# A change to a kernel

A Trainium2 kernel in raw Bass. Each change is traced through the code before it is run; then its result is given, and at the end why.

## The inputs

From the reference program:

~~~python
D_MODEL = 1024
BATCH = 1
SEQ = 512
DEPTH = 2
N_EVEN = (DEPTH + 1) // 2
N_ODD = DEPTH // 2
ALPHA = (2 * DEPTH) ** 0.25
BETA = (8 * DEPTH) ** -0.25
LN_EPS = 1e-5
MLSTM_HEADS = 4
RET_HEADS = 4
HEAD_DIM = D_MODEL // 8
MLSTM_W = MLSTM_HEADS * HEAD_DIM
RET_W = RET_HEADS * HEAD_DIM
CHUNK = 128
CONV_WIDTH = 4
IN0_SPLITS = (MLSTM_W, 2 * MLSTM_W, 3 * MLSTM_W, 4 * MLSTM_W,
              4 * MLSTM_W + MLSTM_HEADS, 4 * MLSTM_W + 2 * MLSTM_HEADS,
              4 * MLSTM_W + 2 * MLSTM_HEADS + RET_W,
              4 * MLSTM_W + 2 * MLSTM_HEADS + 2 * RET_W,
              4 * MLSTM_W + 2 * MLSTM_HEADS + 3 * RET_W)
IN0_COLS = 4 * MLSTM_W + 2 * MLSTM_HEADS + 4 * RET_W
DIL_HEADS = 8
DIL_DH = D_MODEL // 16
DIL_W = DIL_HEADS * DIL_DH
DIL_CONFIGS = ((128, 1), (512, 4), (2048, 16))
IN1_COLS = len(DIL_CONFIGS) * 3 * DIL_W
N_EXPERTS = 32
N_GROUPS = 4
EXPERTS_PER_GROUP = N_EXPERTS // N_GROUPS
TOP_K = 2
D_EXPERT = D_MODEL // 4
MOE_BLOCK = 128
def setup_inputs(seed: int = 0) -> dict:
    key = jax.random.key(seed)
    ks = jax.random.split(key, 18)
    f32 = jnp.float32
    def nrm(k, shape, scale):
        return jax.random.normal(k, shape, f32) * scale
    return {
        "x": nrm(ks[0], (BATCH, SEQ, D_MODEL), 1.0),
        "w_in_even": nrm(ks[1], (N_EVEN, D_MODEL, IN0_COLS), D_MODEL ** -0.5),
        "i_bias": nrm(ks[2], (N_EVEN, MLSTM_HEADS), 0.1),
        "f_bias": jnp.linspace(3.0, 6.0, MLSTM_HEADS)[None] + nrm(ks[3], (N_EVEN, MLSTM_HEADS), 0.1),
        "conv_w": nrm(ks[4], (N_EVEN, CONV_WIDTH, 2 * MLSTM_W), CONV_WIDTH ** -0.5),
        "conv_b": nrm(ks[5], (N_EVEN, 2 * MLSTM_W), 0.02),
        "mlstm_norm_g": 1.0 + nrm(ks[6], (N_EVEN, MLSTM_W), 0.02),
        "ret_norm_g": 1.0 + nrm(ks[7], (N_EVEN, RET_W), 0.02),
        "w_out_even": nrm(ks[8], (N_EVEN, MLSTM_W + RET_W, D_MODEL), (MLSTM_W + RET_W) ** -0.5 * BETA),
        "w_in_odd": nrm(ks[9], (N_ODD, D_MODEL, IN1_COLS), D_MODEL ** -0.5),
        "w_out_odd": nrm(ks[10], (N_ODD, DIL_W, D_MODEL), DIL_W ** -0.5 * BETA),
        "router_w": nrm(ks[11], (D_MODEL, N_EXPERTS), D_MODEL ** -0.5),
        "router_bias": nrm(ks[12], (N_EXPERTS,), 0.01),
        "w_gate": nrm(ks[13], (DEPTH, N_EXPERTS, D_MODEL, D_EXPERT), D_MODEL ** -0.5),
        "w_up": nrm(ks[14], (DEPTH, N_EXPERTS, D_MODEL, D_EXPERT), D_MODEL ** -0.5),
        "w_down": nrm(ks[15], (DEPTH, N_EXPERTS, D_EXPERT, D_MODEL), D_EXPERT ** -0.5 * BETA),
        "ln_g": 1.0 + nrm(ks[16], (DEPTH, 2, D_MODEL), 0.02),
        "ln_b": nrm(ks[17], (DEPTH, 2, D_MODEL), 0.02),
    }
def setup_inputs(seed=0):
    import zlib
    import numpy as np
    out = dict(_drawn_inputs(seed))
    spreads = {}
    factors = {'i_bias': 200.0, 'conv_b': 3.12, 'ret_norm_g': 3.468}
    for name, (base, spread) in spreads.items():
        noise = np.random.default_rng([zlib.crc32(name.encode()), seed]).standard_normal(out[name].shape)
        drawn = base * np.exp(spread * noise) if base else spread * noise
        out[name] = __import__('jax').numpy.asarray(drawn.astype(out[name].dtype))
    for name, factor in factors.items():
        out[name] = (out[name] * factor).astype(out[name].dtype)
    return out
~~~

## The kernel

This version passes the check below. Parts that the changes do not touch are left out, as marked.

~~~python
import concourse.bass as bass
from concourse import mybir
from contextlib import ExitStack, contextmanager
class Count:
    def __init__(self, eng, name="count"):
        self.eng, self.reg = eng, eng.alloc_register(name)
    def wait(self, sem, value, met):
        self.eng.reg_mov(self.reg, value)
        value = self.eng.snap(self.reg)
        self.eng.wait_ge(met, 1)
        self.eng.wait_ge(sem, value)
class Order:
    def __init__(self, eng, sem, count=None):
        self.eng, self.sem, self.n, self.loop = eng, sem, 0, None
        self.count = count or Count(eng)
    def __call__(self, ins, plain=False):
        self.n += 1
        ins.then_inc(self.sem, 1)
        value = self.n if self.loop is None else self.loop + self.n
        if plain:
            self.count.wait(self.sem, value, self.sem)
        else:
            self.eng.wait_ge(self.sem, value)
    @contextmanager
    def rolled(self, i, per_iter, iters):
        start = self.n
        self.loop, self.n = i * per_iter + start, 0
        yield
        assert self.n == per_iter, f"{self.n} links per iteration, not {per_iter}"
        self.loop, self.n = None, start + per_iter * iters
def trunk(nc, x, w_in_even, i_bias, f_bias, conv_w, conv_b, mlstm_norm_g, ret_norm_g, w_out_even,
# ... lines 32 to 34 left out
    ALU, ACT, AX = mybir.AluOpType, mybir.ActivationFunctionType, mybir.AxisListType
    ds = bass.ds
    P = 128
    T, D = x.shape[1], x.shape[2]
    NT, KT = T // P, D // P
    HD = D // 8
    NH = 4
    VW = HD + 1
    DH = D // 16
    E, EG = w_gate.shape[1], 8
    F = w_gate.shape[3]
    B = 64
    NBLK = 48
    NPAIR = NBLK // 2
    NCOL = NPAIR + 4
    EMPTY = 4096
    ALPHA = 4.0 ** 0.25
    EPS = 1e-5
    BIG = 1e30
    C = 512
    SCALE = HD ** -0.5
    OFF = (0, 512, 896, 1152)
    IN_QR = 4 * NH * HD + 2 * NH
    GATE0 = 4 * NH * HD
    LOG_GAMMA = [-0.03174869831458027, -0.01574835696813892, -0.007843177461025893, -0.003913899321136329]
    SLOPES = [2.0 ** -(h + 1) for h in range(8)]
    ctx = ExitStack()
    with ctx:
        KB = 1024
        BASE = 20 * KB
        class Zone:
            def __init__(self, start, size):
                self.at, self.end = start, start + size
            def take(self, name, shape, dt):
                n = 1
                for s in shape[1:]:
                    n *= s
                n *= 2 if dt == bf16 else 4
                t = nc.alloc_sbuf_tensor_at(name, shape, dt, offset=self.at)
                self.at += (n + 31) // 32 * 32
                assert self.at <= self.end, name
                return t
        const = Zone(BASE, 18 * KB)
        ident = const.take("ident", [P, P], f32)
        dist = const.take("dist", [P, T], f32)
        mask = const.take("mask", [P, P], f32)
        near = const.take("near", [P, 2, 256], f32)
        before = const.take("before", [P, P], bf16)
# ... lines 83 to 103 left out
        XZ = BASE + 34 * KB
# ... lines 105 to 123 left out
        R = BASE + 66 * KB
# ... lines 125 to 212 left out
        bank = [ctx.enter_context(nc.psum_tensor(f"bank{i}", [P, 512], f32)) for i in range(8)]
        y_rows = [nc.dram_tensor(f"y_rows{i}", [2 * T, D], f32).ap() for i in range(2)]
        SR = 8 * DH + 16
        far = nc.dram_tensor("far_rows", [T, SR], f32).ap()
        def sem(name):
            return ctx.enter_context(nc.semaphore(name))
        x_in, gate_in, cw_in, gb_in, gn_in, rw_in = (sem(s) for s in
            ("x_in", "gate_in", "cw_in", "gb_in", "gn_in", "rw_in"))
# ... lines 221 to 238 left out
        mbd_ready, o_read, yn_ready, y_done = (sem(s) for s in
            ("masked_m_ready", "heads_out_read", "head_normed", "y_done"))
        ln_nmr, ln_norm, ln_scaled = (sem(s) for s in ("ln_coeffs", "ln_normed", "ln_scaled"))
        ln_out = [sem("ln_out_even_tiles"), sem("ln_out_odd_tiles")]
        hi_ready, lo_ready = sem("h_hi_ready"), sem("h_lo_ready")
# ... lines 244 to 272 left out
        def unit_src(w, row0, col):
            return w[row0:row0 + 4 * P, col].rearrange("(k p) c -> p k c", p=P)
        def perm(ap):
            return ap.rearrange("p (j a) -> p a j", a=4)
        def wait_ln(eng, n, t):
            eng.wait_ge(ln_out[t % 2], 2 * n + t // 2 + 1)
        def mlstm_out(par, t):
            return bank[6 + par][:, t * VW:(t + 1) * VW] if t < 3 else bank[3 * par + 2][:, 256:256 + VW]
        block = ctx.enter_context(nc.Block())
        @block.sync
        def _(sp):
            sp.dma_start(h[:, :, :], x[0].rearrange("(t p) d -> p t d", p=P)).then_inc(x_in, 16)
            def load_unit(u, slot, w, row0, col):
                sp.wait_ge(w_lo, u + 1)
                sp.dma_start(raw[slot][:, :, :], unit_src(w, row0, col)).then_inc(raw_in[slot], 16)
            def load_ln(n):
                for t in (2, 3) if n else ():
                    wait_ln(sp, n - 1, t)
                for i, w in enumerate((ln_g, ln_b)):
                    sp.dma_start(lngb[:, i, :], w[n // 2, n % 2:n % 2 + 1, :].to_broadcast([P, D]))\
                      .then_inc(ln_in, 16)
            def load_gate_up(l, par, experts, done):
                for b, e in enumerate(experts):
                    for i, w in enumerate((w_gate, w_up)):
                        sp.dma_start(wgu[:, par, b, i, :, :].rearrange("p k f -> p (k f)"),
                                     w[l][ds(e, 1)].rearrange("a (p k) f -> p (a k f)", p=P)).then_inc(done, 16)
            def load_down(l, par, experts, done):
                for b, e in enumerate(experts):
                    sp.dma_start(wd[:, par, b, :, :].rearrange("p k n -> p (k n)"),
                                 w_down[l][ds(e, 1)].rearrange("a (p k) n -> p (a k n)", p=P)).then_inc(done, 16)
            def early_down(l):
                for par in range(2):
                    load_down(l, par, (2 * par, 2 * par + 1), wd_in[l][par])
            def early_gate_up(l):
                for par in range(2):
                    load_gate_up(l, par, (2 * par, 2 * par + 1), wgu_in[l][par])
# ... lines 309 to 312 left out
                def block_experts(j):
                    return [sp.value_load(be[0:1, ds(j + b, 1)], min_val=0, max_val=E - 1) for b in range(2)]
# ... lines 315 to 332 left out
            def load_y(l):
                sp.wait_ge(moe_done[l], 1)
                for t in range(NT):
                    sp.dma_start(y2[t][:, :], y_rows[l][2 * t * P:2 * (t + 1) * P, :]
                                 .rearrange("(p c) d -> p (c d)", c=2)).then_inc(y2_in[t], 16)
# ... lines 338 to 388 left out
        def _(pool):
            link = Order(pool, pool_o)
            column_reg = pool.alloc_register("column")
            def column(value):
                pool.reg_mov(column_reg, value)
                return pool.snap(column_reg, min_val=0, max_val=NCOL - 1)
            pool.memset(wif_hi[:, :, :].bitcast(f32), 0.0)
            pool.memset(wif_lo[:, :, :].bitcast(f32), 0.0).then_inc(gate_zero, 1)
            for t in (ident, mask):
                pool.memset(t[:, :], 0.0)
            pool.memset(before[:, :], 1.0)
# ... lines 400 to 408 left out
            for i in range(8):
                pool.memset(nslope[:, i:i + 1], -SLOPES[i])
                pool.memset(thr[:, i:i + 1], float(B * i))
            exact = dict(allow_small_or_imprecise_dtypes=True)
            pool.iota(dist[:, :], pattern=[[1, T]], base=0, channel_multiplier=-1, **exact)
            pool.iota(row128[:, :], pattern=[[1, P]], base=0, channel_multiplier=0, **exact)
            link(pool.iota(dst_of[:, :, :], pattern=[[1, 2], [2 * P, NT]], base=-EMPTY,
                           channel_multiplier=2, **exact))
            pool.affine_select(out=ident[:, :], in_=ident[:, :], compare_op=ALU.not_equal, fill=1.0,
                               base=0, pattern=[[-1, P]], channel_multiplier=1)
            pool.affine_select(out=mask[:, :], in_=mask[:, :], compare_op=ALU.is_ge, fill=BIG,
# ... lines 420 to 422 left out
            pool.affine_select(out=sel4[:, :, :], in_=sel4[:, :, :], compare_op=ALU.not_equal, fill=1.0,
                               base=0, pattern=[[-1, NH], [0, P]], channel_multiplier=1)
            pool.affine_select(out=dist[:, :], in_=dist[:, :], compare_op=ALU.is_ge, fill=BIG,
                               base=0, pattern=[[1, T]], channel_multiplier=-1)
            link(pool.iota(near[:, 0, :], pattern=[[-1, 256]], base=P, channel_multiplier=1, **exact))
# ... lines 428 to 446 left out
                def tap(m, n):
                    return cw[:, ds(i, 1), m:m + 1].rearrange("p a b -> p (a b)").to_broadcast([P, n])
# ... lines 449 to 460 left out
            def masked_m(pair):
                for par in range(2):
                    n = 2 * pair + par
                    if pair == 3:
                        pool.wait_ge(d_ready, n - 1)
                    pool.tensor_tensor(
                        mbd[par][:, :, :], mb[:, n - NH, :].rearrange("p (j t) -> p j t", t=P),
                        mask[:, None, :].to_broadcast([P, NT, P]), ALU.add).then_inc(mbd_ready, 1)
            def head_gain(pair):
                for par in range(2):
                    n = 2 * pair + par
                    pool.wait_ge(yn_ready, n + 1)
                    hd, branch = n % NH, 1 - n // NH
                    dst = og[:, branch, :, hd * HD:(hd + 1) * HD]
                    other = dst if branch else gn[:, 0:1, hd * HD:(hd + 1) * HD].to_broadcast([P, NT, HD])
                    pool.tensor_tensor(dst, hm[par][:, :, :], other, ALU.mult).then_inc(y_done, 1)
            pool.wait_ge(mb_sb, 2)
# ... lines 478 to 483 left out
            def ln_shift(n):
                pool.wait_ge(ln_in, 32 * (n + 1))
                for t in (0, 2):
                    pool.wait_ge(ln_scaled, 2 * n + t // 2 + 1)
                    pool.tensor_tensor(h[:, t, :], h[:, t, :], lngb[:, 1, :], ALU.add).then_inc(ln_out[0], 1)
            def dispatch(l):
                def scatter(par, rows_of):
                    pool.indirect_dma_start(
                        out=y_rows[l], out_offset=bass.IndirectOffsetOnAxis(ap=sidx[par][:, 0:1], axis=0),
                        in_=rows_of, in_offset=None,
                        bounds_check=2 * T - 1, oob_is_err=False).then_inc(y_out[l][par], 16)
# ... lines 495 to 507 left out
                with pool.Fori(0, iters) as it, moved.rolled(it, 2, 0):
                    for par in range(2):
# ... lines 510 to 512 left out
                        link.count.wait(y_out[l][par], 16 * it + 16, consts)
                        moved(pool.tensor_copy(sidx[par][:, :], td[:, ds(col, 1)]), plain=True)
                        scatter(par, yt[par][:, :])
                for par in range(2):
# ... lines 517 to 524 left out
            def stage_q(hp, par, first=False):
                rr = slice(64 * par, 64 * par + 64)
                ins = None if first else pool.tensor_copy(qz[par][rr, :, :], q3[rr, :, ds(hp, 1), :].rearrange("p g a t -> p (g a) t"))
                if not first:
                    ins.then_inc(qz_ready, 1)
                if isinstance(hp, int):
                    pool.wait_ge(qz_ready, 2 * hp + par + 1)
                else:
                    link.count.wait(qz_ready, 2 * hp + (par + 1), consts)
                pool.tensor_tensor(bh[par][:, :, :], near[:, :, :],
                                   nslope[:, None, ds(2 * hp + par, 1)].to_broadcast([P, 2, 256]), ALU.mult)\
                    .then_inc(bh_ready, 1)
            stage_q(0, 0, first=True)
            pool.wait_ge(bh_ready, 1)
            stage_q(0, 1)
# ... lines 540 to 554 left out
        def _(act):
# ... lines 556 to 570 left out
            def split_xt(base, tiles):
                for k in tiles:
                    act.wait_ge(xt_ps, base + k + 1)
                    act.activation(xt_hi[:, k, :], bank[k][:, :], ACT.Copy).then_inc(xt_h, 1)
            def split_unit(u, slot):
                act.wait_ge(raw_in[slot], u * 8 + (16 - 8 * slot) if not isinstance(u, int)
                            else 16 * (u // 2 + 1))
                act.wait_ge(unit_done, u + 1)
                act.activation(wh[slot][:, :, :], raw[slot][:, :, :], ACT.Copy).then_inc(w_hi, 1)
            def evacuate(c, dsts, scale=1.0):
                act.wait_ge(unit_done, 2 * c + 4)
                for dst, src in dsts:
                    ins = act.activation(dst, src, ACT.Copy, scale=scale)
                ins.then_inc(ev_a, 1)
# ... lines 585 to 594 left out
            with act.Fori(0, 2) as j:
                for i in range(4):
# ... lines 597 to 601 left out
                    elif i == 2:
                        dsts = [(v[:, ds(j, 1), b, :, 0:HD].rearrange("p a h e -> p (a h) e"),
                                 bank[st + b][:, :].rearrange("p (h e) -> p h e", e=HD)) for b in range(2)]
                    else:
                        dsts = [(og[:, ds(j, 1), b, :].rearrange("p a t -> p (a t)"), bank[st + b][:, :])
                                for b in range(2)]
# ... lines 608 to 617 left out
            def stage_k(pair):
                for par in range(2):
                    n = 2 * pair + par
                    if pair:
                        act.wait_ge(s_ready, n - 1)
                    act.activation(ks[par][:, :], qk[:, 1 - n // NH, 1, n % NH, :], ACT.Copy, scale=SCALE)\
                       .then_inc(ks_ready, 1)
            def decays(pair):
                for par in range(2):
# ... lines 627 to 629 left out
                    if n < NH:
                        act.activation(dd[par][:, 0:T], dist[:, :], ACT.Exp, scale=lgam[:, n:n + 1])\
                           .then_inc(d_ready, 1)
                        continue
# ... lines 634 to 660 left out
            def ln_normalise(n):
                act.wait_ge(ln_nmr, n + 1)
                for t in range(NT):
                    act.activation(h[:, t, :], h[:, t, :], ACT.Identity, scale=rstd[:, t:t + 1],
                                   bias=nmr[:, t:t + 1]).then_inc(ln_norm, 1)
# ... lines 666 to 679 left out
            def experts(l):
                def keep_rows(n, half):
                    act.wait_ge(xg_tr[l], 2 * n + (half + 1))
                    act.activation(xgt[:, 4 * half:4 * half + 2, :], bank[0][:, :].rearrange("p (k t) -> p k t", k=2),
                                   ACT.Copy).then_inc(xgt_a[l], 1)
                def silu(q, par):
                    act.wait_ge(gu_done[l], q + (par + 3))
                    act.wait_ge(hh_ready[l], q + (par + 1))
                    act.activation(sg[par][:, :], bank[2 + par][:, 0:F], ACT.Silu).then_inc(sg_ready[l], 1)
                def hidden_t(q, par):
                    act.wait_ge(ht_tr[l], q + (par + 3))
                    act.wait_ge(dn_done[l], q + (par + 1))
                    act.activation(htt[par][:, :, :], bank[4][:, 0:2 * P].rearrange("p (k t) -> p k t", t=P),
                                   ACT.Copy).then_inc(ht_sb[l], 1)
                def y_gated(q, par, it):
                    act.wait_ge(dn_done[l], q + (par + 3))
                    act.wait_ge(y_out[l][par], 16 * it + 16)
                    act.activation(yt[par][:, 0:512], bank[5][:, :], ACT.Copy,
                                   scale=gt[:, ds(q + par, 1)]).then_inc(ya_ready[l], 1)
                for half in range(2):
                    keep_rows(0, half)
                act.wait_ge(tb_ready, l + 1)
                iters = act.value_load(ni[0:1, 1:2], min_val=1, max_val=NBLK // 4)
                with act.Fori(0, iters) as it:
                    q = 2 * it
                    silu(q, 0)
                    silu(q, 1)
                    for par in range(2):
                        keep_rows(it + 1, par)
                        hidden_t(q, par)
                        y_gated(q, par, it)
# ... lines 711 to 717 left out
            def odd_evac(c, st, dst, src_of, scale=1.0):
                evacuate(c, [(dst(b), src_of(bank[st + b][:, :])) for b in range(2)], scale)
            def q_scale(i):
                return 1.0 if i else DH ** -0.5
            for i, t in enumerate((q3, k3)):
                split_unit(U_ODD + 2 * i + 2, 0)
# ... lines 724 to 736 left out
            def exps(hp, k):
                lay = k % 2
                act.wait_ge(nm_ready, 4 * hp + (k + 1))
                for t in range(NT):
                    cols = slice(P, 256) if (lay == 0 and t == 0) else slice(0, 256)
                    ins = act.activation(sc[lay][:, t, cols], sc[lay][:, t, cols], ACT.Exp,
                                         bias=nm[lay][:, t:t + 1],
                                         accum_out=dn[:, lay, t, ds(2 * hp + k // 2, 1)])
                ins.then_inc(p_ready, 1)
            def keep_weights(hp, k):
                lay = k % 2
                act.wait_ge(t_ready, 4 * hp + (k + 1))
                act.wait_ge(o2_ready, 4 * hp + (k + 1))
                lo = P if lay == 0 else 0
                act.activation(ptt[lay][:, 0:2, :].rearrange("p a c -> p (a c)")[:, lo:512],
                               bank[4][:, lo:512], ACT.Copy).then_inc(pta, 1)
            def pair_steps(hp, last):
                for k in range(4):
                    if not (last and k == 3):
                        exps(hp, k + 1)
                    keep_weights(hp, k)
            exps(0, 0)
            with act.Fori(0, 3) as hp:
                pair_steps(hp, False)
            pair_steps(3, True)
            act.wait_ge(mx_ready, 1)
            link(act.activation(w1[:, :, :], w1[:, :, :], ACT.Exp))
# ... lines 764 to 770 left out
        def _(dve):
# ... lines 772 to 778 left out
            def split_xt(base, tiles):
                for k in tiles:
                    dve.wait_ge(xt_h, base + k + 1)
                    dve.tensor_tensor(xt_lo[:, k, :], bank[k][:, :], xt_hi[:, k, :], ALU.subtract)\
                       .then_inc(xt_l, 1)
            def split_unit(u, slot):
                dve.wait_ge(w_hi, u + 1)
                dve.tensor_tensor(wl[slot][:, :, :], raw[slot][:, :, :], wh[slot][:, :, :], ALU.subtract)\
                   .then_inc(w_lo, 1)
            def evacuate(c, dsts, scale=None):
                dve.wait_ge(unit_done, 2 * c + 4)
                for dst, src in dsts:
                    ins = (dve.tensor_scalar(dst, src, scale, None, ALU.mult) if scale
                           else dve.tensor_copy(dst, src))
                ins.then_inc(ev_d, 1)
            def rsqrt(var, n):
                y, w, s = rstd[:, 0:n], nwt[:, 0:n], nmr[:, 0:n]
                link(dve.tensor_scalar(s, var, EPS, None, ALU.add))
                link(dve.tensor_scalar(y.bitcast(i32), s.bitcast(i32), -0.5, 1597463007.0, ALU.mult, ALU.add))
                for _ in range(3):
                    link(dve.scalar_tensor_tensor(w, y, -0.5, y, ALU.mult, ALU.mult))
                    link(dve.tensor_tensor(w, w, s, ALU.mult))
                    link(dve.scalar_tensor_tensor(y, w, 1.5, y, ALU.add, ALU.mult))
# ... lines 802 to 835 left out
            with dve.Fori(0, 2) as j:
                for i in range(4):
# ... lines 838 to 842 left out
                    elif i == 2:
                        dsts = [(v[:, ds(j, 1), b, :, 0:HD].rearrange("p a h e -> p (a h) e"),
                                 bank[st + b][:, :].rearrange("p (h e) -> p h e", e=HD)) for b in (2, 3)]
                    else:
                        dsts = [(og[:, ds(j, 1), b, :].rearrange("p a t -> p (a t)"), bank[st + b][:, :])
                                for b in (2, 3)]
# ... lines 849 to 856 left out
            def weigh(pair):
                for par in range(2):
# ... lines 859 to 867 left out
                    for kb in range(NT):
                        w = T - P * kb
                        o = 0 if n < NH else OFF[kb]
                        ins = dve.tensor_tensor(pt[pair % 2][par][:, OFF[kb]:OFF[kb] + w], src[kb], dd[par][:, o:o + w],
                                                ALU.mult)
                    ins.then_inc(pt_ready, 1)
            def pair_stats(src_of):
                for c in range(8):
                    ins = dve.bn_stats(stat[:, c, :], src_of(c // NT, c % NT))
                link(ins)
                for c in range(8):
                    ins = dve.bn_aggr(mv[:, c, :], stat[:, c, :])
                link(ins)
                rsqrt(mv[:, :, 1], 8)
            def pair_normalise(pair, src_of):
                for par in range(2):
                    if pair:
                        dve.wait_ge(y_done, 2 * pair + par - 1)
                    for t in range(NT):
                        c = NT * par + t
                        ins = dve.tensor_scalar(hm[par][:, t, :], src_of(par, t), mv[:, c, 0:1], rstd[:, c:c + 1],
                                                ALU.subtract, ALU.mult)
                    ins.then_inc(yn_ready, 1)
                dve.wait_ge(yn_ready, 2 * pair + 2)
            def finish_retention(pair):
                def out_of(par, t):
                    return bank[6 + par][:, t * HD:(t + 1) * HD]
                dve.wait_ge(o_ready, 2 * pair + 2)
                pair_stats(out_of)
                pair_normalise(pair, out_of)
                dve.tensor_copy(nwt[:, 0:1], rstd[:, 0:1]).then_inc(o_read, 1)
# ... lines 899 to 933 left out
            def tile_stats(t, s):
                return dve.bn_stats(stat[:, 2 * t + s, :], h[:, t, s * C:(s + 1) * C])
            def residual(chunk, units, st, half):
                dve.wait_ge(unit_done, units + 2)
                for t in range(NT):
                    hs = h[:, t, half * C:(half + 1) * C]
                    ins = dve.scalar_tensor_tensor(hs, hs, ALPHA, bank[st + t][:, :], ALU.mult, ALU.add)
                ins.then_inc(ev_d, 1)
                dve.wait_ge(ev_d, chunk + 1 + 2)
                for t in range(NT):
                    ins = tile_stats(t, half)
                link(ins)
            def layer_norm(n):
# ... lines 947 to 950 left out
                dve.scalar_tensor_tensor(nmr[:, 0:NT], mv[:, 0:NT, 0], -1.0, rstd[:, 0:NT], ALU.mult, ALU.mult)\
                   .then_inc(ln_nmr, 1)
                dve.wait_ge(ln_in, 32 * (n + 1))
                for t in range(NT):
                    dve.wait_ge(ln_norm, 4 * n + t + 1)
                    ins = dve.tensor_tensor(h[:, t, :], h[:, t, :], lngb[:, 0, :], ALU.mult)
                    if t % 2 == 0:
                        ins.then_inc(ln_scaled, 1)
                    else:
                        link(ins)
                        dve.tensor_tensor(h[:, t, :], h[:, t, :], lngb[:, 1, :], ALU.add).then_inc(ln_out[1], 1)
# ... lines 962 to 1050 left out
            def experts(l, made):
                def keep_rows(n, half):
                    dve.wait_ge(xg_tr[l], 2 * n + (half + 1))
                    dve.tensor_copy(xgt[:, 4 * half + 2:4 * half + 4, :],
                                    bank[1][:, :].rearrange("p (k t) -> p k t", k=2)).then_inc(xgt_d[l], 1)
                def hidden(q, par):
                    dve.wait_ge(sg_ready[l], q + (par + 1))
                    dve.wait_ge(ht_tr[l], q + (par + 1))
                    dve.tensor_tensor(hh[par][:, :], sg[par][:, :], bank[2 + par][:, F:2 * F], ALU.mult)\
                       .then_inc(hh_ready[l], 1)
                def y_gated(q, par, it):
                    dve.wait_ge(dn_done[l], q + (par + 3))
                    dve.wait_ge(y_out[l][par], 16 * it + 16)
                    dve.tensor_scalar(yt[par][:, 512:D], bank[6][:, :], gt[:, ds(q + par, 1)], None, ALU.mult)\
                       .then_inc(yd_ready[l], 1)
                for half in range(2):
                    keep_rows(0, half)
                dve.wait_ge(tb_ps, l + 1)
                tb = bank[6]
                dve.tensor_scalar(td[:, :], tb[:, 0:NCOL], float(EMPTY), None, ALU.add)
                dve.tensor_copy(gt[:, :], tb[:, NCOL:2 * NCOL]).then_inc(tb_ready, 1)
                picks(l, made, 2)
                iters = dve.value_load(ni[0:1, 1:2], min_val=1, max_val=NBLK // 4)
                with dve.Fori(0, iters) as it, made.rolled(it, 4, 0):
                    q = 2 * it
                    hidden(q, 0)
                    hidden(q, 1)
                    keep_rows(it + 1, 0)
                    y_gated(q, 0, it)
                    keep_rows(it + 1, 1)
                    picks(l, made, q + 4)
                    y_gated(q, 1, it)
            def add_experts(l):
                for t in range(NT):
                    dve.wait_ge(y2_in[t], 16 * (l + 1))
                    link(dve.scalar_tensor_tensor(h[:, t, :], h[:, t, :], ALPHA, y2[t][:, 0:D], ALU.mult, ALU.add))
                    link(dve.tensor_tensor(h[:, t, :], h[:, t, :], y2[t][:, D:2 * D], ALU.add))
                    for s in range(2):
                        ins = tile_stats(t, s)
                link(ins)
            split_xt(8, range(KT))
            split_unit(U_WOUT + 2, 0)
            split_unit(U_WOUT + 3, 1)
            residual(8, U_WOUT + 2, 0, 0)
            residual(9, U_WOUT + 4, 4, 1)
            layer_norm(0)
            made = Order(dve, pick_o[0], link.count)
            route(0, made)
            experts(0, made)
            add_experts(0)
            layer_norm(1)
            for u in range(2):
                split_xt(16, range(4 * u, 4 * u + 4))
                split_unit(U_ODD + u, u)
            def odd_evac(c, st, dst, src_of, scale=None):
                evacuate(c, [(dst(b), src_of(bank[st + b][:, :])) for b in (2, 3)], scale)
            def q_scale(i):
                return None if i else DH ** -0.5
            for i, t in enumerate((q3, k3)):
                split_unit(U_ODD + 2 * i + 2, 0)
                odd_evac(10 + i, 4 * i, lambda b: t[:, 0, b, :], lambda s: s, q_scale(i))
                split_unit(U_ODD + 2 * i + 3, 1)
            with dve.Fori(1, 3) as g:
                for i, t in enumerate((q3, k3)):
                    split_unit(4 * g + (U_ODD + 2 * i + 2), 0)
                    odd_evac(2 * g + (10 + i), 4 * i,
                             lambda b: t[:, ds(g, 1), b, :].rearrange("p g (a j) -> p (g a) j", a=4),
                             perm, q_scale(i))
                    split_unit(4 * g + (U_ODD + 2 * i + 3), 1)
            for g in range(3):
                split_unit(U_ODDV + 2 * g + 2, 0)
                odd_evac(16 + g, 4 * (g % 2), lambda b: v3[:, g, b, :], lambda s: s)
                split_unit(U_ODDV + 2 * g + 3, 1)
            dve.wait_ge(unit_done, U_WOUT2 + 2)
            dve.memset(qz[0][64:P, :, :], 0.0)
            dve.memset(qz[1][0:64, :, :], 0.0)
            dve.wait_ge(ev_d, 19 + 2)
            dve.wait_ge(ev_a, 17 + 2)
            dve.tensor_copy(qz[0][0:64, :, :], q3[0:64, :, 0, :]).then_inc(qz_ready, 1)
            def biased(hp, k):
                lay, hd = k % 2, 2 * hp + k // 2
                if lay == 0:
                    dve.wait_ge(bh_ready, hd + 1)
                if isinstance(hp, int):
                    dve.wait_ge(s2_ready, 4 * hp + k + 3)
                else:
                    link.count.wait(s2_ready, 4 * hp + (k + 3), consts)
                for t in range(NT):
                    c = slice(P, 256) if (lay == 0 and t == 0) else slice(0, 256)
                    bk = bank[2 * lay + t // 2][:, 256 * (t % 2):256 * (t % 2) + 256]
                    ins = dve.tensor_tensor_reduce(out=sc[lay][:, t, c], in0=bk[:, c], in1=bh[k // 2 % 2][:, lay, c],
                                                   scale=1.0, scalar=-3.0e38, op0=ALU.add, op1=ALU.max,
                                                   accum_out=mm[lay][:, t:t + 1])
                link(ins)
                dve.tensor_scalar(nm[lay][:, :], mm[lay][:, :], -1.0, None, ALU.mult).then_inc(nm_ready, 1)
                dve.tensor_copy(ms[:, lay, :, ds(hd, 1)].rearrange("p t a -> p (t a)"), mm[lay][:, :])\
                   .then_inc(sb_ready, 1)
            def keep_weights(hp, k):
                dve.wait_ge(t_ready, 4 * hp + (k + 1))
                dve.wait_ge(o2_ready, 4 * hp + (k + 1))
                dve.tensor_copy(ptt[k % 2][:, 2:4, :].rearrange("p a c -> p (a c)"), bank[5][:, :])\
                   .then_inc(ptd, 1)
            def keep_out(hp, k):
                par, lay = k // 2, k % 2
                dve.wait_ge(o2_ready, 4 * hp + (k + 3))
                dve.wait_ge(qz_ready, 2 * hp + 2)
                dve.tensor_copy(
                    q3[:, lay, ds(hp, 1), :].rearrange("p g (t u c) -> p (g t) u c", t=NT, u=2)[:, :, par, :],
                    bank[6 + lay][:, 0:NT * DH].rearrange("p (t c) -> p t c", c=DH)).then_inc(oe_ready, 1)
            def pair_steps(hp, last):
                for k in range(4):
                    if not (last and k == 3):
                        biased(hp, k + 1)
                    keep_weights(hp, k)
                    if k:
                        keep_out(hp, k - 1)
                keep_out(hp, 3)
            biased(0, 0)
            with dve.Fori(0, 3) as hp, link.rolled(hp, 4, 3):
                pair_steps(hp, False)
            pair_steps(3, True)
            dve.wait_ge(far_in, 32)
            m1, d1, m2, d2 = ms[:, 0, :, :], dn[:, 0, :, :], me[:, :, 0:8], me[:, :, 8:16]
            dve.wait_ge(p_ready, 16)
            link(dve.tensor_tensor(mx[:, :, :], m1, m2, ALU.max))
            link(dve.tensor_tensor(w1[:, :, :], m1, mx[:, :, :], ALU.subtract))
            dve.tensor_tensor(w2[:, :, :], m2, mx[:, :, :], ALU.subtract).then_inc(mx_ready, 1)
            dve.wait_ge(we_ready, 1)
            link(dve.tensor_tensor(dsum[:, :, :], w1[:, :, :], d1, ALU.mult))
            link(dve.tensor_tensor(mx[:, :, :], w2[:, :, :], d2, ALU.mult))
            link(dve.tensor_tensor(dsum[:, :, :], dsum[:, :, :], mx[:, :, :], ALU.add))
            link(dve.reciprocal(dsum[:, :, :], dsum[:, :, :]))
            link(dve.tensor_tensor(w1[:, :, :], w1[:, :, :], dsum[:, :, :], ALU.mult))
            dve.tensor_tensor(w2[:, :, :], w2[:, :, :], dsum[:, :, :], ALU.mult).then_inc(wn_ready, 1)
            def near_out(hp):
                return q3[:, 0, hp, :].rearrange("p (t u c) -> p t u c", t=NT, u=2)
            for hp in range(4):
                ins = dve.tensor_tensor(near_out(hp), near_out(hp),
                                        w1[:, :, 2 * hp:2 * hp + 2, None].to_broadcast([P, NT, 2, DH]), ALU.mult)
            link(ins)
            for hp in range(4):
                dve.wait_ge(far_scaled, hp + 1)
                o2 = q3[:, 2, :, 2 * DH * hp:2 * DH * (hp + 1)].rearrange("p t (u c) -> p t u c", u=2)
                dve.tensor_tensor(near_out(hp), near_out(hp), o2, ALU.add).then_inc(yo_ready, 1)
            split_xt(24, range(4))
            residual(19, U_WOUT2 + 1, 4, 0)
            residual(20, U_WOUT2 + 2, 0, 1)
            layer_norm(2)
            made = Order(dve, pick_o[1], link.count)
            route(1, made)
            experts(1, made)
            add_experts(1)
            layer_norm(3)
        @block.tensor
        def _(pe):
            pe.sem_inc(unit_done, 2)
            pe.sem_inc(s2_ready, 2)
            pe.sem_inc(o2_ready, 2)
            for l in range(2):
                pe.sem_inc(gu_done[l], 2)
                pe.sem_inc(dn_done[l], 2)
                pe.sem_inc(ht_tr[l], 2)
            def transpose_tiles(nk, src):
                for k in range(nk):
                    for t in range(NT):
                        ins = pe.transpose(bank[k][:, t * P:(t + 1) * P], src(k, t), ident[:, :])
                    ins.then_inc(xt_ps, 1)
            def unit(u, slot, half, out_of, x_cols=None, nk=8, xt_from=None):
                pe.wait_ge(w_lo, u + 3)
                if xt_from is not None:
                    pe.wait_ge(xt_l, xt_from + min(4 * (half + 1), nk))
                for i in range(4):
                    for kk in range(4):
                        k = 4 * half + kk
                        for n, (xp, wp) in enumerate(((xt_hi, wh), (xt_hi, wl), (xt_lo, wh))):
                            if x_cols is None:
                                a, b = wp[slot][:, kk, i * P:(i + 1) * P], xp[:, k, :]
                            else:
                                a, b = x_cols(xp, k, i), wp[slot][:, kk, :]
                            ins = pe.matmul(out_of(i), a, b, start=(k == 0 and n == 0),
                                            stop=(k == nk - 1 and n == 2))
                ins.then_inc(unit_done, 1)
            def in_order(xp, k, i):
                return xp[:, k, i * P:(i + 1) * P]
            def by_residue(xp, k, i):
                return perm(xp[:, k, :])[:, i, :]
            def chunk(c, a, u, st, x_cols=None, xt_from=None):
                pe.wait_ge(ev_d, c + 1)
                if a is not None:
                    pe.wait_ge(ev_a, a + 1)
                for half in range(2):
                    unit(u + half, half, half, lambda i: bank[st + i][:, :], x_cols, xt_from=xt_from)
            pe.wait_ge(consts, 1)
            pe.wait_ge(x_in, 16)
            transpose_tiles(KT, lambda k, t: h[:, t, k * P:(k + 1) * P])
            pe.wait_ge(cw_in, 32)
            pe.wait_ge(xt_l, KT)
            for k in range(8):
                ins = pe.transpose(bank[6][:, 5 * k:5 * k + 5], cwr[0:5, k * P:(k + 1) * P], ident[0:5, 0:5])
            ins.then_inc(cw_ps, 1)
            pe.wait_ge(gate_lo, 1)
            for k in range(KT):
                for n, (xp, wp) in enumerate(((xt_hi, wif_hi), (xt_hi, wif_lo), (xt_lo, wif_hi))):
                    ins = pe.matmul(bank[7][:, :], wp[:, k, :], xp[:, k, :], start=(k == 0 and n == 0),
                                    stop=(k == KT - 1 and n == 2))
            ins.then_inc(gate_tr, 1)
            with pe.Fori(0, 2) as j:
                chunk(4 * j, 4 * j, 8 * j, 0)
                pe.wait_ge(rows_ready, 1)
                pe.wait_ge(cw_sb, 1)
                chunk(4 * j + 1, 4 * j + 1, 8 * j + 2, 4)
                chunk(4 * j + 2, 4 * j + 2, 8 * j + 4, 0, in_order)
                chunk(4 * j + 3, 4 * j + 3, 8 * j + 6, 4, in_order)
            pe.wait_ge(ev_a, 7 + 2)
            pe.wait_ge(ev_d, 7 + 2)
            for i in range(NH):
                ins = pe.matmul(bank[i][:, :], sel4[0:4, i, :], mrow[0:4, :], start=True, stop=True)
            ins.then_inc(mb_ps, 1)
            pe.wait_ge(ev_a, 8 + 2)
            pe.wait_ge(ev_d, 8 + 2)
            for t in range(NT):
                ins = pe.transpose(bank[4][:, 64 * t:64 * t + 64], rows[:, t * P:(t + 1) * P], ident[0:64, 0:64])
            ins.then_inc(uc_ps, 1)
            pe.wait_ge(mb_sb, 2)
            pe.wait_ge(uc_sb, 1)
            def scores(pair):
                for par in range(2):
                    n = 2 * pair + par
                    pe.wait_ge(ks_ready, n + 1)
                    if pair:
                        pe.wait_ge(pt_ready, n - 1)
                    b = 3 * par
                    dst = (bank[b][:, :], bank[b + 1][:, 0:384], bank[b + 2][:, 0:256], bank[b + 1][:, 384:512])
                    for kb in range(NT):
                        ins = pe.matmul(dst[kb], ks[par][:, kb * P:(kb + 1) * P],
                                        qk[:, 1 - n // NH, 0, n % NH, kb * P:T], start=True, stop=True)
                    ins.then_inc(s_ready, 1)
            def mix(pair):
                for par in range(2):
                    n = 2 * pair + par
                    pe.wait_ge(pt_ready, n + 1)
                    if pair:
                        pe.wait_ge(o_read, pair)
                    for t in range(NT):
                        if n < NH:
                            dst, width = bank[6 + par][:, t * HD:(t + 1) * HD], HD
                        else:
                            dst, width = mlstm_out(par, t), VW
                        for kb in range(t + 1):
                            c = OFF[kb] + (t - kb) * P
                            ins = pe.matmul(dst, pt[pair % 2][par][:, c:c + P], v[:, 1 - n // NH, kb, n % NH, 0:width],
                                            start=(kb == 0), stop=(kb == t))
                    ins.then_inc(o_ready, 1)
            scores(0)
            for pair in range(4):
                if pair < 3:
                    scores(pair + 1)
                mix(pair)
            pe.wait_ge(y_done, 8)
            pe.wait_ge(o_read, 4)
            transpose_tiles(KT, lambda k, t: og[:, k // 4, t, (k % 4) * HD:(k % 4 + 1) * HD])
            chunk(8, None, U_WOUT, 0, in_order, xt_from=KT)
            chunk(9, None, U_WOUT + 2, 4, in_order)
            def router(l):
                pe.wait_ge(rw_in, 32)
                def logits(t):
                    pe.wait_ge(rt_sb, NT * l + t + 1)
                    for k in range(KT):
                        ins = pe.matmul(bank[4][:, t * E:(t + 1) * E], ht[:, k, t * P:(t + 1) * P], rw[:, k, :],
                                        start=(k == 0), stop=(k == KT - 1))
                    return ins
                for t in range(NT):
                    wait_ln(pe, 2 * l, t)
                    if t >= 2:
                        pe.wait_ge(rt_sb, NT * l + t - 1)
                    for k in range(KT):
                        ins = pe.transpose(bank[2 * (t % 2) + k // 4][:, (k % 4) * P:(k % 4 + 1) * P],
                                           h[:, t, k * P:(k + 1) * P], ident[:, :])
                    ins.then_inc(rt_ps, 1)
                    if t:
                        logits(t - 1)
                logits(NT - 1).then_inc(lg_ps, 1)
                pe.wait_ge(oh_ready, l + 1)
                for t in range(NT):
                    for s in range(t + 1):
                        ins = pe.matmul(bank[5][:, t * E:(t + 1) * E], (before if s == t else ones_bf)[:, :],
                                        ohs[:, s, :], start=(s == 0), stop=(s == t))
                for s in range(NT):
                    ins = pe.matmul(bank[5][:, P:P + E], ones_bf[:, :], ohs[:, s, :],
                                    start=(s == 0), stop=(s == NT - 1))
                ins.then_inc(cnt_ps, 1)
            def experts(l):
                pe.wait_ge(lo_ready, NT * (l + 1))
                def rows(n, half):
                    pe.wait_ge(pick_ready[l], n + 1)
                    if not (isinstance(n, int) and half == 0):
                        pe.wait_ge(xgt_a[l], 2 * n + half)
                        pe.wait_ge(xgt_d[l], 2 * n + half)
                    for k in range(4):
                        for t in range(NT):
                            for i, part in enumerate((h_hi, h_lo)):
                                ins = pe.matmul(bank[k // 2][:, (k % 2) * 2 * P:(k % 2 + 1) * 2 * P],
                                                part[:, t, 4 * half + k:D:KT], pick[:, t, :],
                                                start=(t == 0 and i == 0), stop=(t == NT - 1 and i == 1))
                    ins.then_inc(xg_tr[l], 1)
                def gate_up(q, par, it):
                    pe.wait_ge(xgt_a[l], q + 2)
                    pe.wait_ge(xgt_d[l], q + 2)
                    pe.wait_ge(hh_ready[l], q + (par + 1))
                    pe.wait_ge(wgu_in[l][par], 64 * it + 64)
                    for k in range(KT):
                        for b in range(2):
                            ins = pe.matmul(bank[2 + par][B * b:B * (b + 1), :], xgt[:, k, P * par + B * b:P * par + B * (b + 1)],
                                            wgu[:, par, b, :, k, :], start=(k == 0), stop=(k == KT - 1))
                    ins.then_inc(gu_done[l], 1)
                def down(q, par, it):
                    pe.wait_ge(hh_ready[l], q + (par + 3))
                    for k in range(2):
                        ins = pe.transpose(bank[4][:, k * P:(k + 1) * P], hh[par][:, k:F:2], ident[:, :])
                    ins.then_inc(ht_tr[l], 1)
                    pe.wait_ge(tb_ready, l + 1)
                    pe.wait_ge(ht_sb[l], q + (par + 1))
                    pe.wait_ge(wd_in[l][par], 32 * it + 32)
                    pe.wait_ge(ya_ready[l], q + (par + 1))
                    pe.wait_ge(yd_ready[l], q + (par + 1))
                    for n in range(2):
                        for k in range(2):
                            for b in range(2):
                                ins = pe.matmul(bank[5 + n][B * b:B * (b + 1), :], htt[par][:, k, B * b:B * (b + 1)],
                                                wd[:, par, b, k, n * 512:(n + 1) * 512],
                                                start=(k == 0), stop=(k == 1))
                    ins.then_inc(dn_done[l], 1)
                for half in range(2):
                    rows(0, half)
                pe.wait_ge(ab_ready, l + 1)
                for c in range(8):
                    ins = pe.matmul(bank[6][:, 0:2 * NCOL], aoh[:, c, :], bv[:, c, :],
                                    start=(c == 0), stop=(c == 7))
                ins.then_inc(tb_ps, 1)
                pe.wait_ge(blk_ready, l + 1)
                iters = pe.value_load(ni[0:1, 1:2], min_val=1, max_val=NBLK // 4)
                pe.wait_ge(first_right, l + 1)
                with pe.Fori(0, iters) as it:
                    q = 2 * it
                    gate_up(q, 0, it)
                    gate_up(q, 1, it)
                    for par in range(2):
                        rows(it + 1, par)
                        down(q, par, it)
            router(0)
            experts(0)
            for t in (2, 3):
                wait_ln(pe, 1, t)
            pe.wait_ge(moe_done[0], 1)
            transpose_tiles(KT, lambda k, t: h[:, t, k * P:(k + 1) * P])
            for i in range(2):
                chunk(10 + i, 8 + i, U_ODD + 2 * i, 4 * i, xt_from=2 * KT)
            with pe.Fori(1, 3) as g:
                for i in range(2):
                    chunk(2 * g + (10 + i), 2 * g + (8 + i), 4 * g + (U_ODD + 2 * i), 4 * i)
            for g in range(3):
                chunk(16 + g, 14 + g, U_ODDV + 2 * g, 4 * (g % 2), by_residue if g else in_order)
            pe.wait_ge(ev_a, 17 + 2)
            pe.wait_ge(ev_d, 19 + 2)
            def pair_tile(hp, g, cols):
                return k3[:, g, ds(hp, 1), cols].rearrange("p a t -> p (a t)")
            def odd_scores(hp, k):
                par, lay, pair = k // 2 % 2, k % 2, hp + k // 4
                pe.wait_ge(qz_ready, 2 * hp + (k // 2 + 1))
                for t in range(NT):
                    blk = slice(t * P, (t + 1) * P)
                    bk = bank[2 * lay + t // 2][:, 256 * (t % 2):256 * (t % 2) + 256]
                    if lay == 0 and t == 0:
                        ins = pe.matmul(bk[:, P:256], qz[par][:, 0, blk], pair_tile(pair, 0, blk),
                                        start=True, stop=True)
                    elif lay == 0:
                        ins = pe.matmul(bk, qz[par][:, 0, blk], pair_tile(pair, 0, slice((t - 1) * P, (t + 1) * P)),
                                        start=True, stop=True)
                    else:
                        for g in (1, 2):
                            ins = pe.matmul(bk[:, (g - 1) * P:g * P], qz[par][:, g, blk],
                                            pair_tile(pair, g, blk), start=True, stop=True)
                ins.then_inc(s2_ready, 1)
            def weights_t(hp, k):
                lay = k % 2
                pe.wait_ge(p_ready, 4 * hp + (k + 1))
                for t in range(NT):
                    for c in range(2):
                        if lay == 0 and t == 0 and c == 0:
                            continue
                        ins = pe.transpose(bank[4 + t // 2][:, 256 * (t % 2) + c * P:256 * (t % 2) + (c + 1) * P],
                                           sc[lay][:, t, c * P:(c + 1) * P], ident[:, :])
                ins.then_inc(t_ready, 1)
            def odd_mix(hp, k):
                par, lay = k // 2, k % 2
                pe.wait_ge(pta, 4 * hp + (k + 1))
                pe.wait_ge(ptd, 4 * hp + (k + 1))
                pe.wait_ge(oe_ready, 4 * hp + (k + 1))
                hv = lambda g, t: v3[:, g, t, ds((2 * hp + par) * DH, DH)]
                for t in range(NT):
                    o = bank[6 + lay][:, t * DH:(t + 1) * DH]
                    w = lambda c: ptt[lay][:, t, c * P:(c + 1) * P]
                    if lay == 0 and t == 0:
                        ins = pe.matmul(o, w(1), hv(0, 0), start=True, stop=True)
                    else:
                        g = (0, 0) if lay == 0 else (1, 2)
                        s = (t - 1, t) if lay == 0 else (t, t)
                        pe.matmul(o, w(0), hv(g[0], s[0]), start=True, stop=False)
                        ins = pe.matmul(o, w(1), hv(g[1], s[1]), start=False, stop=True)
                ins.then_inc(o2_ready, 1)
            def pair_steps(hp, last):
                for k in range(4):
                    weights_t(hp, k)
                    if not (last and k >= 2):
                        odd_scores(hp, k + 2)
                    odd_mix(hp, k)
            odd_scores(0, 0)
            odd_scores(0, 1)
            with pe.Fori(0, 3) as hp:
                pair_steps(hp, False)
            pair_steps(3, True)
            for hp in range(4):
                pe.wait_ge(yo_ready, hp + 1)
                for t in range(NT):
                    ins = pe.transpose(bank[hp][:, t * P:(t + 1) * P], q3[:, 0, hp, t * P:(t + 1) * P], ident[:, :])
                ins.then_inc(xt_ps, 1)
            pe.wait_ge(xt_l, 3 * KT + 4)
            for c in range(2):
                unit(U_WOUT2 + c, c, 0, lambda i: bank[4 * (1 - c) + i][:, :], in_order, nk=4)
            router(1)
            experts(1)
_INS = ["x", "w_in_even", "i_bias", "f_bias", "conv_w", "conv_b", "mlstm_norm_g", "ret_norm_g", "w_out_even",
        "w_in_odd", "w_out_odd", "router_w", "router_bias", "w_gate", "w_up", "w_down", "ln_g", "ln_b"]
def kernel(**inputs):
    import numpy as _np
    import concourse.bacc as _bacc
    from concourse import mybir as _mybir
    from concourse.bass_utils import run_bass_kernel_spmd as _run
    nc = _bacc.Bacc("TRN2", target_bir_lowering=False, num_devices=1)
    arrays, args = {}, []
    for name in _INS:
        a = _np.ascontiguousarray(inputs[name])
        arrays[f"in_{name}"] = a
        args.append(nc.dram_tensor(f"in_{name}", a.shape, _mybir.dt.from_np(a.dtype), kind="ExternalInput").ap())
    o = nc.dram_tensor("out", inputs["x"].shape, _mybir.dt.float32, kind="ExternalOutput").ap()
    trunk(nc, *args, o)
    r = _run(nc, [arrays], core_ids=[0])
    return r.results[0]["out"]
~~~

## The check

Each version is built for the chip and then run in the instruction-level simulator with its race detector on. The run must end, and the outputs must be finite and agree with the reference within bounds. A version can fail by a data race, a semaphore race, a deadlock, NaN or inf, wrong values, a read of memory that it has not written, or a refusal by the build. The simulator fills memory that was never written with NaN and refuses most reads of bytes that still belong to an earlier tile.

## Change 1, to the kernel above

~~~diff
--- before.py
+++ after.py
@@ -1210,6 +1210,9 @@
                 pe.sem_inc(gu_done[l], 2)
                 pe.sem_inc(dn_done[l], 2)
                 pe.sem_inc(ht_tr[l], 2)
+            def keep_warm(n, b=7):
+                for _ in range(n):
+                    pe.matmul(bank[b][:, :], ident[:, :], dist[:, :], start=True, stop=True)
             def transpose_tiles(nk, src):
                 for k in range(nk):
                     for t in range(NT):
@@ -1319,6 +1322,7 @@
                         ins = pe.matmul(bank[4][:, t * E:(t + 1) * E], ht[:, k, t * P:(t + 1) * P], rw[:, k, :],
                                         start=(k == 0), stop=(k == KT - 1))
                     return ins
+                keep_warm(14, 7 if l else 3)
                 for t in range(NT):
                     wait_ln(pe, 2 * l, t)
                     if t >= 2:
@@ -1330,6 +1334,7 @@
                     if t:
                         logits(t - 1)
                 logits(NT - 1).then_inc(lg_ps, 1)
+                keep_warm(11)
                 pe.wait_ge(oh_ready, l + 1)
                 for t in range(NT):
                     for s in range(t + 1):
@@ -1340,6 +1345,7 @@
                                     start=(s == 0), stop=(s == NT - 1))
                 ins.then_inc(cnt_ps, 1)
             def experts(l):
+                keep_warm(7)
                 pe.wait_ge(lo_ready, NT * (l + 1))
                 def rows(n, half):
                     pe.wait_ge(pick_ready[l], n + 1)
@@ -1402,6 +1408,8 @@
             for t in (2, 3):
                 wait_ln(pe, 1, t)
             pe.wait_ge(moe_done[0], 1)
+            pe.wait_ge(ln_nmr, 2)
+            keep_warm(7)
             transpose_tiles(KT, lambda k, t: h[:, t, k * P:(k + 1) * P])
             for i in range(2):
                 chunk(10 + i, 8 + i, U_ODD + 2 * i, 4 * i, xt_from=2 * KT)
~~~

### Trace

1. The diff, hunk by hunk.
- Hunk 1 adds `keep_warm(n, b=7)`: n matmuls with `ident` [128,128] f32 and `dist` [128,512] f32 into all of `bank[b]`, `start=True, stop=True`, no increment.
- Hunk 2: `keep_warm(14, 7 if l else 3)` at the head of `router(l)`'s tile loop, before `wait_ln`. Bank 3 for l=0, bank 7 for l=1.
- Hunk 3: `keep_warm(11)` after `logits(NT - 1)`, bank 7.
- Hunk 4: `keep_warm(7)` at the head of PE `experts(l)`, bank 7.
- Hunk 5: `pe.wait_ge(ln_nmr, 2)` and `keep_warm(7)` before the second-layer transposes, bank 7.

2. Operands. An output of 512 f32 columns is 2 KiB, exactly one bank, which the Trainium skill's PSUM page allows for one matmul. `ident` and `dist` are f32 tiles of the `const` zone, filled by Pool, and PE passed `pe.wait_ge(consts, 1)` long before. The increment of `consts` is in left-out lines. `dist` holds `BIG` = 1e30 in places; each product is 1e30·1 or 1e30·0, and each output column sums one nonzero term, so nothing overflows. The results are never read. No illegal or NaN operand is shown.

3. Accumulation bits. Does `start=True` damage an open group? Clearing reaches only the target bank. Bank 3 gets its next real writes from the t=1 transposes, issued later on PE; logits accumulate in bank 4, counts in bank 5, gathered rows in 0 and 1. Bank 7 has no open group at any of the five sites, so no partial sum is lost.

4. Hunk 2, l=0: who last read bank 3? `chunk(8, None, U_WOUT, 0, ...)` writes banks 0 to 3. DVE's `residual(8, U_WOUT + 2, 0, 0)` waits for `unit_done` and reads `bank[st + t]`, so t=3 reads bank 3, then does `ins.then_inc(ev_d, 1)`. PE meanwhile issues `chunk(9, None, U_WOUT + 2, 4, in_order)` into banks 4 to 7, then reaches the warm-up matmuls. Does some wait in chunk 9 cover that read?

5. `pe.wait_ge(ev_d, c + 1)` with c=9 wants 10. The initial value is 2, consistent with `pe.wait_ge(ev_d, 8 + 2)` following eight evacuations. Evacuations 0 to 7 therefore give 10, and residual 8 makes it 11, agreeing with its own `dve.wait_ge(ev_d, chunk + 1 + 2)` = 11. Chunk 9 passes before residual 8.

6. The other waits in chunk 9 are `pe.wait_ge(w_lo, u + 3)` for u = U_WOUT+2 and U_WOUT+3. Those are met by `split_unit(U_WOUT + 2, 0)` and `split_unit(U_WOUT + 3, 1)`, which DVE issues before `residual(8, ...)`. `a` is None, so there is no `ev_a` wait, and `xt_from` is None. `pe.wait_ge(rw_in, 32)` is a weight load. The first wait that implies the residual is `wait_ln(pe, 0, 0)`, which now stands after the fourteen matmuls.

7. So the write of bank 3 and DVE's read of it have no semaphore path. In time, chunk 9's 96 matmuls are much longer than four vector operations, so the overlap is unlikely; but that is duration, not order. The architecture page of the Trainium skill says that engines synchronize only through semaphores.

8. Hunk 2, l=1: bank 7. `unit(U_WOUT2 + c, ...)` with c=0 writes banks 4 to 7, and `residual(19, U_WOUT2 + 1, 4, 0)` reads bank 7. Unit c=1 waits only on `w_lo`, whose splits come in the `U_ODDV` loop, earlier than residual 19. `pe.wait_ge(xt_l, 3 * KT + 4)` is also earlier. The same gap recurs.

9. Hunks 3 and 4: bank 7. The last logits follow `wait_ln` for t=3, which follows residual 9 (l=0) or 20 (l=1) on DVE. Printed router and expert lines use banks 0 to 6; parts of `route` and `picks` are left out. No conflict is shown.

10. Hunk 5: can `ln_nmr` reach 2? `layer_norm(0)` and `layer_norm(1)` each increment it, and the second depends on `moe_done[0]`, already awaited by PE. It needs nothing that PE does later, so no deadlock follows. Bank 7 is free there.

11. Weighing: values stay correct, no hang, no build refusal. The fault is the PE write to bank 3 in `router(0)` unordered with the DVE read in `residual(8)`, repeated on bank 7 in `router(1)`. The order is absent on every schedule, though the actual overlap is improbable. The forecast is a data race at the first site, with some chance that a detector going by simulated time sees nothing.

Verdict before the run: it fails with a data race (chance of passing: 32 in 100).

### Result

The version failed with a data race.

~~~text
PsumBankConflict: PSUM bank conflict (core 0): PE WRITE(bank3) and the earlier DVE READ(bank3) both use PSUM bank 3, partitions 0-31, and nothing orders them: the earlier instruction is DVE instruction #281 and engine PE is only synchronized with DVE instructions through #277.
Prior Instruction I-2716 : DVE TensorScalarPtr out=[dt.float32@h_74_set+3072:[[4096, 128], [1, 512]]] in=[dt.float32@h_74_set+3072:[[4096, 128], [1, 512]], 1.4142135623730951, dt.float32@bank3_set:[[512, 128], [1, 512]]] op0=AluOpType.mult reverse0=False op1=AluOpType.add reverse1=False apply_transpose=False is_tensor_scalar_addr=False is_scalar_tensor_tensor=True is_tensor_tensor_scan=False negate_second_output=False  update:S[evacuated_dve]++1
Current Instruction I-4857 :  PE Matmult wait:S[rw_in]>=32 out=[dt.float32@bank3_set:[[512, 128], [1, 512]]] in=[dt.float32@dist_50_set:[[512, 128], [1, 512]], dt.float32@ident_49_set:[[128, 128], [1, 128]]] start_tensor_calc=True stop_tensor_calc=True tile_size=(128, 128) tile_position=(0, 0) 
~~~

## Trying a fix

Steps 4 to 8 found it: DVE #281, I-2716 at `h` offset 3072, is `residual(8)`'s bank 3 read; PE's I-4857 knows DVE only through #277. The repair awaits each residual's `ev_d`: 8+1+2 = 11 for bank 3, 19+1+2 = 22 for step 8's bank 7.

~~~diff
--- before.py
+++ after.py
@@ -1323,4 +1323,5 @@
                                         start=(k == 0), stop=(k == KT - 1))
                     return ins
+                pe.wait_ge(ev_d, 22 if l else 11)
                 keep_warm(14, 7 if l else 3)
                 for t in range(NT):
~~~

Each `ev_d` count is reached only by the residual's last bank read, so both writes become ordered. The residuals need only units already issued by PE, so no deadlock is expected. The next increment, by residual 9 or 20, follows DVE's own wait for the same count, so the new wait should not race. What remains is a left-out user of bank 7 or of the bytes of `dist`, hidden by the first stop; that risk looks small. Chance of passing: 87 in 100.

The patched version passed the check.

The pass confirms that a wait for the residual's own increment orders the bank 3 write, and it orders the bank 7 write in `router(1)` by the same rule. It cures the fault and adds no more order than that. Every warm-up call stays; the one thing given up is the warm-up's overlap with residual 8 or 19. No run tested the 22 alone, and the patched version was not run on a chip.

## Why change 1 failed

The PSUM page of the Trainium skill decides it: a TensorE write and a VectorE read of one bank and quadrant at once raise `PSUM_COLLISION`. Before the change, bank 3 was next written by the t=1 transposes, behind `wait_ln`, which follows both residuals. A chip suffers only if the accesses coincide or the warm-up write comes before the read; chunk 9's 96 matmuls lie between, and nothing guarantees the gap.

The trace in hindsight. The forecast before the run was right. Steps 4 to 7 decided it, and the `rw_in` wait that step 6 names is the one printed on the PE matmul.

Step 3 is false in "any of the five sites": there are four `keep_warm` calls, executed seven times, six of them on bank 7. Its conclusion stands.

Step 5 infers the initial `ev_d` value of 2, whose increment is left out; the patched version's pass agrees with it. Step 9 rests partly on left-out `route` and `picks`; the patched version keeps those warm-ups on bank 7 and passes.

The result settles step 11's doubt about a detector going by simulated time: it objected on missing synchronization. Step 8's second fault never showed in a message, since the run stopped at the first conflict, and the patch closed it before any run could report it.

To carry over. When dummy matmuls are put ahead of an existing wait, find the last access, read or write, of each other engine to the bank they write, and check that a wait before them covers the completion of that access, by value; the bank's next real write may have relied on the wait that now comes after.
